# A change to a kernel

A Trainium2 kernel in Tile. Each change is traced through the code before it is run; then its result is given, and at the end why.

## The inputs

From the reference program:

~~~python
D_MODEL = 1024
BATCH = 1
SEQ = 512
DEPTH = 4
N_MIXERS = 3
RMS_EPS = 1e-6
LN_EPS = 1e-5
CONV_WIDTH = 3
SGU_CHUNK = 128
SGU_HALF = 2 * D_MODEL
SGU_GROUPS = 8
SGU_GROUP_DIM = SGU_HALF // SGU_GROUPS
RET_HEADS = 4
RET_QK_DIM = D_MODEL // RET_HEADS
RET_V_DIM = 2 * D_MODEL // RET_HEADS
RET_CHUNK = 128
ROPE_BASE = 10000.0
D_FF = -(-8 * D_MODEL // (3 * 256)) * 256
N_CONV = (DEPTH + 2) // 3
N_SGU = (DEPTH + 1) // 3
N_RET = DEPTH // 3
kernel_name = "hybrid_conv_sgu_retention_trunk"
_drawn_inputs = setup_inputs
def setup_inputs(seed: int = 0) -> dict:
    key = jax.random.key(seed)
    ks = jax.random.split(key, 20)
    f32 = jnp.float32
    nrm = lambda k, shape, scale: jax.random.normal(k, shape, f32) * scale
    D = D_MODEL
    return {
        "x": nrm(ks[0], (BATCH, SEQ, D), 1.0),
        "norm_mix_g": 1.0 + nrm(ks[1], (DEPTH, D), 0.01),
        "norm_ffn_g": 1.0 + nrm(ks[2], (DEPTH, D), 0.01),
        "final_norm_g": 1.0 + nrm(ks[3], (D,), 0.01),
        "conv_w_in": nrm(ks[4], (N_CONV, D, 3 * D), D ** -0.5),
        "conv_w": nrm(ks[5], (N_CONV, CONV_WIDTH, D), CONV_WIDTH ** -0.5),
        "conv_w_out": nrm(ks[6], (N_CONV, D, D), D ** -0.5),
        "sgu_w_in": nrm(ks[7], (N_SGU, D, 2 * SGU_HALF), D ** -0.5),
        "sgu_ln_g": 1.0 + nrm(ks[8], (N_SGU, SGU_HALF), 0.01),
        "sgu_ln_b": nrm(ks[9], (N_SGU, SGU_HALF), 0.01),
        "sgu_w_s": nrm(ks[10], (N_SGU, SGU_GROUPS, SGU_CHUNK, SGU_CHUNK), SGU_CHUNK ** -0.5),
        "sgu_b_s": 1.0 + nrm(ks[11], (N_SGU, SGU_GROUPS, SGU_CHUNK), 0.1),
        "sgu_w_out": nrm(ks[12], (N_SGU, SGU_HALF, D), SGU_HALF ** -0.5),
        "ret_w_in": nrm(ks[13], (N_RET, D, 6 * D), D ** -0.5),
        "ret_w_out": nrm(ks[14], (N_RET, 2 * D, D), (2 * D) ** -0.5),
        "ffn_w_gate": nrm(ks[15], (DEPTH, D, D_FF), D ** -0.5),
        "ffn_w_up": nrm(ks[16], (DEPTH, D, D_FF), D ** -0.5),
        "ffn_w_down": nrm(ks[17], (DEPTH, D_FF, D), D_FF ** -0.5),
    }
def setup_inputs(seed=0):
    import zlib
    import numpy as np
    out = dict(_drawn_inputs(seed))
    spreads = {}
    factors = {'norm_ffn_g': 4.336,
     'final_norm_g': 36.062,
     'sgu_ln_g': 64.0,
     'sgu_ln_b': 64.0,
     'sgu_b_s': 7.499}
    for name, (base, spread) in spreads.items():
        noise = np.random.default_rng([zlib.crc32(name.encode()), seed]).standard_normal(out[name].shape)
        drawn = base * np.exp(spread * noise) if base else spread * noise
        out[name] = __import__('jax').numpy.asarray(drawn.astype(out[name].dtype))
    for name, factor in factors.items():
        out[name] = (out[name] * factor).astype(out[name].dtype)
    return out
~~~

## The kernel

This version passes the check below.

~~~python
import math
from contextlib import ExitStack, contextmanager
from functools import partial
import numpy as np
import concourse.bacc as bacc
import concourse.bass as bass
import concourse.tile as tile
from concourse import mybir
from concourse.bass_utils import run_bass_kernel_spmd
F32 = mybir.dt.float32
F32R = mybir.dt.float32r
AF = mybir.ActivationFunctionType
ALU = mybir.AluOpType
PSUM = bass.MemoryType.PSUM
P = 128
D = 1024
T = 512
DEPTH = 4
NB = D // P
NT = T // P
FF = 2816
NF = FF // P
H = T // 2
FF_PARTS = ((0, 2), (2, 5), (5, 8), (8, 11))
SGU = 2048
GROUPS = 8
HEADS = 4
QK = 256
VD = 512
RMS_EPS = 1e-6
LN_EPS = 1e-5
LAG = 3
AHEAD = 4
class Kernel:
    def __init__(self, ctx, tc, a):
        self.tc, self.nc, self.a = tc, tc.nc, a
        pool = lambda name, bufs, **kw: ctx.enter_context(tc.tile_pool(name=name, bufs=bufs, **kw))
        self.const = pool("const", 1)
        self.xp = pool("xp", 1)
        self.opp = pool("opp", 16)
        self.raw = pool("raw", 4)
        self.wp = pool("wp", 4)
        self.tmp = pool("tmp", 3)
        self.mcp = pool("mcp", 4)
        self.small = pool("small", 1)
        self.mm = pool("mm", 6, space=PSUM)
        self.aux = pool("aux", 1, space=PSUM)
        self.rps = pool("rps", 1, space=PSUM)
        self.chunks, self.ready, self.next = [], {}, 0
        self.late = self.w7 = None
        self.held = []
    @contextmanager
    def dense(self):
        with (
            self.tc.tile_pool(name="w7", bufs=4, reuse_waits="tile") as self.w7,
            self.tc.tile_pool(name="sums", bufs=2, reuse_waits="tile") as self.sums,
            self.tc.tile_pool(name="hid", bufs=6, reuse_waits="tile") as self.hid,
        ):
            yield
        self.w7 = None
    @contextmanager
    def mixed(self):
        with self.tc.tile_pool(name="blk", bufs=29, reuse_waits="tile") as self.blk:
            yield
    def block(self, name, dt=F32):
        return self.blk.tile([P, T], dt, tag="blk", name=name)
    def pair(self, name, dt=F32R):
        return self.opp.tile([P, 2 * T], dt, tag="op", name=name)
    def temp(self, name, width=2 * T):
        return self.tmp.tile([P, width], F32, tag="tmp", name=name)
    def acc(self, name):
        return self.mm.tile([P, T], F32, tag="mm", name=name)
    def plan(self, src, nk, width):
        self.chunks.append((src, nk, width))
    def plan7(self, src):
        self.chunks.append((src, 0, 0))
    def prepare(self, i):
        nc = self.nc
        src, nk, width = self.chunks[i]
        if nk == 0:
            return self.prepare7(i)
        n = nk * width
        raw = self.raw.tile([P, n], F32, tag="raw", name=f"raw{i}")
        nc.sync.dma_start(raw, src)
        h = self.wp.tile([P, n], F32R, tag="h", name=f"wh{i}")
        nc.scalar.copy(h, raw)
        l = self.wp.tile([P, n], F32R, tag="l", name=f"wl{i}")
        nc.vector.tensor_sub(l, raw, h.bitcast(F32))
        return (h.rearrange("p (k m) -> p k m", k=nk), l.rearrange("p (k m) -> p k m", k=nk))
    def prepare7(self, i):
        nc = self.nc
        src = self.chunks[i][0]
        out = [[] for _ in range(8)]
        for half in range(2):
            raw = self.raw.tile([P, NB // 4, 4, P], F32, tag="raw", name=f"raw{i}{half}")
            nc.sync.dma_start(raw, src[half])
            sums = self.sums.tile([P, NB // 4, 4, P], F32, tag="sums", name=f"sums{i}{half}")
            a11, a12, a22, a21 = (raw[:, :, j] for j in range(4))
            s1, s2, s3, s4 = (sums[:, :, j] for j in range(4))
            nc.gpsimd.tensor_add(s1, a21, a22)
            nc.gpsimd.tensor_sub(s2, s1, a11)
            nc.gpsimd.tensor_sub(s4, a12, s2)
            nc.vector.tensor_sub(s3, a11, a21)
            for x, n, first, pool in ((raw, 3, 0, self.w7), (sums, 4, 3, self.wp)):
                h, l = (pool.tile([P, NB // 4, n, P], F32R, tag=part, name=f"w{part}{i}{half}{n}") for part in "hl")
                self.split(x[:, :, :n], h, l)
                for j in range(n):
                    out[first + j] += [(h[:, k, j], l[:, k, j]) for k in range(NB // 4)]
        return out
    def weights(self):
        i = self.next
        for j in range(i, min(i + AHEAD, len(self.chunks))):
            seven = self.chunks[j][1] == 0
            if j > i and seven and not self.w7:
                break
            if j not in self.ready:
                self.ready[j] = self.prepare(j)
            if j > i and seven:
                break
        self.next += 1
        return self.ready.pop(i)
    def split(self, src, h, l):
        self.nc.scalar.copy(h, src)
        self.nc.vector.tensor_sub(l, src, h.bitcast(F32))
    def split_block(self, src, name):
        h, l = self.block(name + "h", F32R), self.block(name + "l", F32R)
        self.split(src, h, l)
        return h, l
    def product(self, ps, terms, first=True, last=True, more=False):
        nc = self.nc
        seq = []
        for lh, ll, rh, rl in terms[:-1]:
            seq += [(lh, rh), (lh, rl)]
        seq += [(ll, rh) for lh, ll, rh, rl in terms[:-1]]
        lh, ll, rh, rl = terms[-1]
        seq += [(lh, rh), (lh, rl), (ll, rh)]
        for i, (x, y) in enumerate(seq):
            nc.tensor.matmul(
                ps, x, y, start=first and i == 0, stop=last and i == len(seq) - 1, skip_group_check=more
            )
    def columns(self, name, acts):
        ps = self.acc(name)
        nk = 0
        while nk < len(acts):
            h, l = self.weights()
            n = h.shape[1]
            self.product(
                ps,
                [(h[:, k], l[:, k], acts[nk + k][0], acts[nk + k][1]) for k in range(n)],
                nk == 0,
                nk + n == len(acts),
            )
            nk += n
        return ps
    def columns7(self, name, then, hold=False):
        nc = self.nc
        w = self.weights()
        c1, c5, c2 = (self.acc(name + n)[:, :H] for n in "152")
        m1, u2, m5 = (self.mcp.tile([P, H], F32, tag="mc", name=name + "m") for i in range(3))
        xs, xt = self.xs, self.xt
        def part(ps, slot, op, at, first):
            at = slice(at * H, (at + 1) * H)
            self.product(
                ps,
                [(*w[slot][k], o[0][:, at], o[1][:, at]) for k, o in enumerate(op)],
                first,
                more=not first,
            )
        part(c1, 0, xs, 1, True)
        nc.scalar.copy(m1, c1)
        part(c5, 3, xt, 0, True)
        nc.scalar.copy(m5, c5)
        self.finish(hold)
        y = self.temp(name + "y")
        part(c1, 4, xt, 1, False)
        nc.scalar.copy(u2, c1)
        part(c2, 1, xs, 3, True)
        nc.vector.tensor_add(y[:, H : 2 * H], c2, m1)
        part(c5, 6, xs, 2, False)
        nc.vector.tensor_add(y[:, :H], c5, u2)
        part(c1, 5, xt, 2, False)
        nc.vector.tensor_add(y[:, 2 * H : 3 * H], c1, m5)
        def end():
            part(c1, 2, xt, 3, False)
            self.held.append(partial(then, y, c1))
        self.late = end
    def finish(self, hold=False):
        end, self.late = self.late, None
        if end:
            end()
        if not hold:
            for then in self.held:
                then()
            self.held = []
    def rows(self, name, acts):
        out = [self.acc(f"{name}{c}") for c in range(NT)]
        nk = 0
        while nk < len(acts):
            h, l = self.weights()
            n = h.shape[1]
            for c in range(NT):
                t = slice(c * P, (c + 1) * P)
                self.product(
                    out[c],
                    [(acts[nk + k][0][:, t], acts[nk + k][1][:, t], h[:, k], l[:, k]) for k in range(n)],
                    nk == 0,
                    nk + n == len(acts),
                )
            nk += n
        return out
    def squares(self, src):
        nc = self.nc
        sq = self.temp("sq")
        nc.scalar.activation(sq, src, AF.Square)
        if self.sum is None:
            self.sum = self.small.tile([P, T], F32, tag="sum", name="sum", bufs=1)
            nc.gpsimd.tensor_scalar_add(sq[:, T:], sq[:, T:], RMS_EPS * D / P)
            nc.gpsimd.tensor_add(self.sum, sq[:, :T], sq[:, T:])
        else:
            nc.gpsimd.tensor_add(self.sum, self.sum, sq[:, :T])
            nc.gpsimd.tensor_add(self.sum, self.sum, sq[:, T:])
    def rsqrt(self, ps, out, t):
        nc = self.nc
        nc.scalar.sqrt(out, ps)
        nc.vector.reciprocal(out, out)
        nc.vector.tensor_mul(t, out, out)
        nc.vector.scalar_tensor_tensor(t, t, -0.5, ps, ALU.mult, ALU.mult)
        nc.vector.scalar_tensor_tensor(out, t, 1.5, out, ALU.add, ALU.mult)
    def scale_of(self, total, mean, r, t, parts=1):
        ps = self.aux.tile([P, T], F32, tag="aux", name="scale")
        self.tc.keep_in_program_order(self.nc.tensor.matmul(ps, mean, total, start=True, stop=True))
        for i in range(parts):
            s = slice(i * T // parts, (i + 1) * T // parts)
            self.rsqrt(ps[:, s], r[:, s], t[:, s])
        return r
    def scale_in_psum(self):
        t = self.hid.tile([P, 2 * T], F32, tag="hid", name="rs")
        r = self.scale_of(self.sum, self.mean_d, t[:, :T], t[:, T:])
        ps = self.rps.tile([P, T], F32, tag="r", name="rps")
        self.nc.scalar.copy(ps, r)
        r2 = self.small.tile([P, H], F32, tag="r2", name="r2")
        self.nc.vector.tensor_copy(r2, r[:, H:])
        return ps, r2
    def scale_of_tokens(self, total, name):
        nc = self.nc
        ps = self.aux.tile([P, NT], F32, tag="aux", name=name + "ps")
        for c in range(NT):
            nc.tensor.matmul(ps[:, c : c + 1], total[:, c * P : (c + 1) * P], self.mean_d[:, :1], start=True, stop=True)
        r = self.small.tile([P, NT], F32, tag="rtok", name=name)
        t = self.small.tile([P, NT], F32, tag="rt", name=name + "t")
        self.rsqrt(ps, r, t)
        return r
    def operand(self, k, g, seven):
        nc = self.nc
        x = self.x[k]
        h, l = self.pair(f"xh{k}"), self.pair(f"xl{k}")
        gm = lambda b: self.gain[:, g * NB + 2 * k + b : g * NB + 2 * k + b + 1]
        self.xs[k] = (h, l)
        for b in range(2):
            s = slice(b * T, (b + 1) * T)
            nc.scalar.mul(h[:, s], x[:, s], gm(b))
            nc.vector.scalar_tensor_tensor(l[:, s], x[:, s], gm(b), h[:, s].bitcast(F32), ALU.mult, ALU.subtract)
        if not seven:
            return
        xg, xt = self.temp("xg"), self.temp("xt")
        for b in range(2):
            s = slice(b * T, (b + 1) * T)
            nc.gpsimd.tensor_scalar(xg[:, s], x[:, s], gm(b), None, ALU.mult)
        q = lambda t, i: t[:, i * H : (i + 1) * H]
        b12, b11, b22, b21 = (q(xg, i) for i in range(4))
        t1, t2, t3, t4 = (q(xt, i) for i in range(4))
        nc.vector.tensor_sub(t1, b12, b11)
        nc.gpsimd.tensor_sub(t2, b22, t1)
        nc.vector.tensor_sub(t3, b22, b12)
        nc.gpsimd.tensor_sub(t4, b21, t2)
        th, tl = self.pair(f"th{k}"), self.pair(f"tl{k}")
        self.split(xt, th, tl)
        self.xt[k] = (th, tl)
    def blocks(self):
        return [(h[:, s], l[:, s]) for h, l in self.xs for s in (slice(0, T), slice(T, 2 * T))]
    def leave(self, acts, g, seven=False, final=True, midway=None):
        nc = self.nc
        if final:
            self.xs, self.xt, self.sum = [None] * (NB // 2), [None] * (NB // 2), None
        self.finish()
        for m in range(NB):
            ps = self.columns("out", acts)
            if midway and m == 2:
                midway()
            x = self.x[m // 2]
            s = slice(m % 2 * T, (m % 2 + 1) * T)
            nc.vector.tensor_add(x[:, s], ps, x[:, s])
            if final and m % 2:
                if g is not None:
                    self.operand(m // 2, g, seven)
                self.squares(x)
    def times(self, out, y, c, f):
        nc = self.nc
        n = 3 * H
        nc.vector.tensor_mul(out[:, :n], y[:, :n], f[:, :n])
        nc.vector.tensor_mul(out[:, n:], c, f[:, n:])
    def normed(self, y, c):
        nc = self.nc
        r, r2 = self.r
        nc.vector.tensor_mul(y[:, :T], y[:, :T], r)
        nc.vector.tensor_mul(y[:, T : T + H], y[:, T : T + H], r[:, :H])
        nc.vector.tensor_mul(y[:, T + H :], c, r2)
    def normed_again(self, y):
        y = y.rearrange("p (b t) -> p b t", b=2)
        self.nc.vector.tensor_mul(y, y, self.r[0].unsqueeze(1).broadcast_to([P, 2, T]))
    def ffn(self, i, g, seven):
        nc = self.nc
        self.r = before = None
        for lo, hi in FF_PARTS:
            hid = []
            gate = []
            def gated(y, c, gate=gate):
                if self.r is None:
                    self.r = self.scale_in_psum()
                self.normed(y, c)
                nc.scalar.activation(y, y, AF.Silu)
                self.normed_again(y)
                gate.append(y)
            def upped(y, c, gate=gate, hid=hid):
                self.times(y, y, c, gate.pop())
                h = self.hid.tile([P, 2 * T], F32R, tag="hid", name="hidh")
                l = self.hid.tile([P, 2 * T], F32R, tag="hid", name="hidl")
                self.split(y, h, l)
                hid.extend([(h[:, :T], l[:, :T]), (h[:, T:], l[:, T:])])
            for m in range(lo, hi):
                self.columns7("pg", gated)
                if before:
                    self.leave(before, g, seven, False)
                    before = None
                self.columns7("pu", upped, m == 0)
            before = hid
        self.finish()
        self.leave(hid, g, seven)
    def conv(self, j, g, seven):
        nc = self.nc
        self.r = None
        cw = self.conv_w
        acts, got = [], []
        def first(y, c):
            if self.r is None:
                self.r = self.scale_in_psum()
            self.normed(y, c)
            self.normed_again(y)
            got.append(y)
        def second(y, c):
            cz = got.pop()
            self.times(cz, y, c, cz)
            got.append((cz, y))
        def third(m, y, c):
            cz, o = got.pop()
            tap = lambda b, k: cw[:, (j * NB + 2 * m + b) * 3 + k : (j * NB + 2 * m + b) * 3 + k + 1]
            for b in range(2):
                s = b * T
                nc.scalar.mul(o[:, s : s + T], cz[:, s : s + T], tap(b, 2))
                for k in (1, 0):
                    d = 2 - k
                    nc.vector.scalar_tensor_tensor(
                        o[:, s + d : s + T], cz[:, s : s + T - d], tap(b, k), o[:, s + d : s + T], ALU.mult, ALU.add
                    )
            self.normed_again(o)
            self.times(y, y, c, o)
            h = self.hid.tile([P, 2 * T], F32R, tag="hid", name="yh")
            l = self.hid.tile([P, 2 * T], F32R, tag="hid", name="yl")
            self.split(y, h, l)
            acts.extend([(h[:, :T], l[:, :T]), (h[:, T:], l[:, T:])])
        for m in range(NB // 2):
            self.columns7("pc", first)
            self.columns7("pz", second, m == 0)
            self.columns7("pb", partial(third, m))
            if m == 1:
                self.leave(acts[:2], g, final=False)
        self.finish()
        self.leave(acts[2:], g, seven)
    def sgu(self, j, g, seven):
        nc, a = self.nc, self.a
        cg = SGU // T
        acts = self.blocks()
        v, rt = [], None
        stats = self.small.tile([P, NT, cg, 6], F32, tag="stats", name="stats")
        for q in range(cg):
            ps = self.rows("pv", acts)
            if rt is None:
                rt = self.scale_of_tokens(self.sum, "rt")
                r = self.scale_of(self.sum, self.mean_d, self.block("r"), self.temp("rs", T))
            v.append([])
            for c in range(NT):
                if c % 2 == 0:
                    two = self.pair("v", F32)
                t = two[:, c % 2 * T : (c % 2 + 1) * T]
                nc.scalar.activation(t, ps[c], AF.Gelu, scale=rt[:, c : c + 1])
                nc.vector.bn_stats(stats[:, c, q], t)
                v[q].append(t)
        mv = self.small.tile([P, NT, 2], F32, tag="mv", name="mv")
        for c in range(NT):
            nc.vector.bn_aggr(mv[:, c], stats[:, c])
        rstd = self.small.tile([P, NT], F32, tag="rstd", name="rstd")
        t = self.small.tile([P, NT], F32, tag="rt", name="rstdt")
        nc.vector.tensor_scalar(mv[:, :, 1], mv[:, :, 1], LN_EPS, None, ALU.add)
        self.rsqrt(mv[:, :, 1], rstd, t)
        def layer_norm(q):
            gb = self.temp("gb")
            lg, lb = gb[:, :T], gb[:, T:]
            s = slice(q * T, (q + 1) * T)
            nc.sync.dma_start(lg, a["sgu_ln_g"][j, s].partition_broadcast(P))
            nc.sync.dma_start(lb, a["sgu_ln_b"][j, s].partition_broadcast(P))
            for c in range(NT):
                t = v[q][c]
                nc.vector.tensor_scalar(t, t, mv[:, c, 0:1], rstd[:, c : c + 1], ALU.subtract, ALU.mult)
                nc.gpsimd.tensor_mul(t, t, lg)
                nc.vector.tensor_add(t, t, lb)
        ws, bs = [], []
        for k in range(2):
            w = self.block("ws")
            w4 = w.rearrange("p (g t) -> p g t", t=P)
            nc.sync.dma_start(w4, a["sgu_w_s"][j, :, 4 * k : 4 * k + 4, :])
            nc.gpsimd.affine_select(
                w4, w4, pattern=[[0, 4], [1, P]], compare_op=ALU.is_ge, fill=0.0, base=0, channel_multiplier=-1
            )
            ws.append(w)
            b = self.block("bs")
            nc.sync.dma_start(b, a["sgu_b_s"][j].rearrange("g t -> (g t)")[k * T : (k + 1) * T].partition_broadcast(P))
            bs.append(b)
        for half in range(2):
            us, u = [], []
            for n in range(NB + LAG):
                m = half * NB + n
                if n < NB:
                    ps = self.columns("pu", acts)
                    u.append(self.block("u"))
                    nc.vector.tensor_mul(u[n], ps, r)
                    nc.scalar.activation(u[n], u[n], AF.Gelu)
                if m % 4 == 0 and n < NB:
                    layer_norm(m // 4)
                if n < LAG:
                    continue
                m -= LAG
                grp = m * P // (SGU // GROUPS)
                at = slice((grp % 4) * P, (grp % 4 + 1) * P)
                col = slice((m % 4) * P, (m % 4 + 1) * P)
                ps = self.acc("ps")
                for c in range(NT):
                    nc.tensor.matmul(
                        ps[:, c * P : (c + 1) * P], v[m // 4][c][:, col], ws[grp // 4][:, at], start=True, stop=True
                    )
                s = self.temp("s", T)
                nc.vector.tensor_add(
                    s.rearrange("p (c t) -> p c t", c=NT),
                    ps.rearrange("p (c t) -> p c t", c=NT),
                    bs[grp // 4][:, at].unsqueeze(1).broadcast_to([P, NT, P]),
                )
                nc.vector.tensor_mul(s, s, u[n - LAG])
                us.append(self.split_block(s, "us"))
            self.leave(us, g, seven, half == 1)
    def retention(self, j, g, seven):
        nc, a = self.nc, self.a
        acts = self.blocks()
        cs = self.pair("cs", F32)
        cos, sin = cs[:, :T], cs[:, T:]
        rr = self.pair("rr", F32)
        nc.sync.dma_start(cos, a["cos"])
        nc.sync.dma_start(sin, a["sin"])
        mean_v = self.block("mean_v")[:, :P]
        nc.gpsimd.memset(mean_v, 1.0 / VD)
        r = rt = None
        y = []
        for hd in range(HEADS):
            rot = []
            for which in ("q", "k"):
                p1 = self.columns(which + "1", acts)
                if r is None:
                    r = self.scale_of(self.sum, self.mean_d, rr[:, :T], rr[:, T:])
                    rt = self.scale_of_tokens(self.sum, "rt")
                    nc.vector.tensor_mul(cos, cos, r)
                    nc.vector.tensor_mul(sin, sin, r)
                p2 = self.columns(which + "2", acts)
                t13, t24 = self.pair("t13", F32), self.temp("t24")
                t1, t3, t2, t4 = t13[:, :T], t13[:, T:], t24[:, :T], t24[:, T:]
                nc.vector.tensor_mul(t1, p1, cos)
                nc.vector.tensor_mul(t2, p2, sin)
                nc.vector.tensor_sub(t1, t1, t2)
                nc.vector.tensor_mul(t3, p2, cos)
                nc.vector.tensor_mul(t4, p1, sin)
                nc.vector.tensor_add(t3, t3, t4)
                h, l = self.pair(which + "h"), self.pair(which + "l")
                self.split(t13, h, l)
                rot.append([(t13[:, s], h[:, s], l[:, s]) for s in (slice(0, T), slice(T, 2 * T))])
            q, k = rot
            pv = self.rows("pv", acts)
            v = []
            for c in range(NT):
                t = self.block("v") if c == NT - 1 else self.temp("v", T)
                nc.scalar.mul(t, pv[c], rt[:, c : c + 1])
                v.append(t if c == NT - 1 else self.split_block(t, "v"))
            dec = self.block("dec")
            nc.sync.dma_start(dec, a["decay"][hd])
            sc = []
            for c in range(NT):
                n = T - c * P
                ps = self.acc("ps")
                key, qry = slice(c * P, (c + 1) * P), slice(c * P, T)
                if c < NT - 1:
                    self.product(
                        ps[:, :n],
                        [(k[b][1][:, key], k[b][2][:, key], q[b][1][:, qry], q[b][2][:, qry]) for b in range(2)],
                    )
                    t = self.temp("s", T)
                else:
                    for b in range(2):
                        nc.tensor.matmul(ps[:, :n], k[b][0][:, key], q[b][0][:, qry], start=b == 0, stop=b == 1)
                    t = self.block("s")
                nc.vector.tensor_mul(t[:, :n], ps[:, :n], dec[:, :n])
                if c < NT - 1:
                    h, l = self.block("sh", F32R), self.block("sl", F32R)
                    nc.scalar.copy(h[:, :n], t[:, :n])
                    nc.vector.tensor_sub(l[:, :n], t[:, :n], h[:, :n].bitcast(F32))
                    sc.append((h, l))
                else:
                    sc.append(t)
            gate = []
            for e in range(VD // P):
                gate.append(self.gate(acts, r))
                if e < VD // P - 2:
                    continue
                for f in range(3) if e == VD // P - 2 else [3]:
                    ps = self.acc("po")
                    col = slice(f * P, (f + 1) * P)
                    for c in range(NT - 1):
                        n = T - c * P
                        self.product(
                            ps[:, c * P :],
                            [(v[c][0][:, col], v[c][1][:, col], sc[c][0][:, :n], sc[c][1][:, :n])],
                            c == 0,
                            False,
                        )
                    nc.tensor.matmul(ps[:, T - P :], v[-1][:, col], sc[-1][:, :P], start=False, stop=True)
                    if f == 0:
                        osum = self.block("osum")
                        nc.scalar.activation(osum, ps, AF.Square)
                        nc.gpsimd.tensor_scalar_add(osum, osum, RMS_EPS * VD / P)
                    else:
                        sq = self.temp("osq", T)
                        nc.scalar.activation(sq, ps, AF.Square)
                        nc.gpsimd.tensor_add(osum, osum, sq)
                    nc.vector.tensor_mul(gate[f], ps, gate[f])
            ro = rr[:, T:]
            scale = partial(self.scale_of, osum, mean_v, ro, self.temp("rs", T))
            if y and hd < HEADS - 1:
                self.leave(y, g, seven, False, scale)
                y = []
            else:
                scale()
            for e in range(VD // P):
                nc.vector.tensor_mul(gate[e], gate[e], ro)
                y.append(self.split_block(gate[e], "y"))
        self.leave(y, g, seven)
    def gate(self, acts, r):
        ps = self.columns("pg", acts)
        t = self.block("gate")
        self.nc.vector.tensor_mul(t, ps, r)
        self.nc.scalar.activation(t, t, AF.Silu)
        return t
    def plan_down(self, i, lo, hi):
        for m in range(NB):
            self.plan(self.a["ffn_w_down"][i, m][:, 2 * lo * P : 2 * hi * P], 2 * (hi - lo), P)
    def run(self):
        nc, a = self.nc, self.a
        for i in range(DEPTH):
            j, kind = divmod(i, 3)
            if kind == 0:
                for pairs, lo, hi in (((0, 1), 0, 2), ((2, 3), 2, NB)):
                    for m in pairs:
                        for part in (1, 2, 0):
                            self.plan7(a["conv_w_in"][j, part * NB // 2 + m])
                    for m in range(NB):
                        self.plan(a["conv_w_out"][j, m][:, lo * P : hi * P], hi - lo, P)
            elif kind == 1:
                for q in range(4):
                    for c in range(4):
                        self.plan(a["sgu_w_v"][j, q, c], 2, T)
                for half in range(2):
                    for m in range(half * NB, half * NB + NB):
                        self.plan(a["sgu_w_u"][j, m], NB, P)
                    for m in range(NB):
                        self.plan(a["sgu_w_out"][j, m, half], NB, P)
            else:
                for hd in range(HEADS):
                    for base in (0, NB):
                        for b in range(2):
                            self.plan(a["ret_w_qk"][j, base + 2 * hd + b], NB, P)
                    for c in range(4):
                        self.plan(a["ret_w_v"][j, hd, c], 2, T)
                    for e in range(4):
                        self.plan(a["ret_w_g"][j, 4 * hd + e], NB, P)
                    if 0 < hd < HEADS - 1:
                        for m in range(NB):
                            self.plan(a["ret_w_out"][j, m][:, (hd - 1) * VD : hd * VD], VD // P, P)
                for m in range(NB):
                    self.plan(a["ret_w_out"][j, m][:, (HEADS - 2) * VD :], 2 * VD // P, P)
            for m in range(NF // 2):
                self.plan7(a["ffn_w_gate"][i, m])
                for lo, hi in FF_PARTS:
                    if hi == m:
                        self.plan_down(i, lo, hi)
                self.plan7(a["ffn_w_up"][i, m])
            self.plan_down(i, *FF_PARTS[-1])
        half = NB // 2
        self.x = [self.xp.tile([P, 2 * T], F32, name=f"x{k}") for k in range(half)]
        self.xs, self.xt, self.sum = [None] * half, [None] * half, None
        self.gain = self.const.tile([P, (2 * DEPTH + 1) * NB], F32, name="gain")
        self.conv_w = self.const.tile([P, 2 * NB * 3], F32, name="conv_w")
        for k in range(half):
            nc.scalar.dma_start(
                self.x[k].rearrange("p (b t) -> p b t", b=2),
                a["x"][2 * k * P : 2 * (k + 1) * P, :].rearrange("(b p) t -> p b t", b=2),
            )
            if k == 0:
                nc.scalar.dma_start(self.gain, a["gain"])
        nc.scalar.dma_start(self.conv_w, a["conv_w"])
        self.mean_d = self.const.tile([P, P], F32, name="mean_d")
        nc.gpsimd.memset(self.mean_d, 1.0 / D)
        for k in range(half):
            self.operand(k, 0, True)
        for k in range(half):
            self.squares(self.x[k])
        with self.dense():
            self.conv(0, 1, True)
            self.ffn(0, 2, False)
        with self.mixed():
            self.sgu(0, 3, True)
        with self.dense():
            self.ffn(1, 4, False)
        with self.mixed():
            self.retention(0, 5, True)
        with self.dense():
            self.ffn(2, 6, True)
            self.conv(1, 7, True)
            self.ffn(3, None, False)
        two = self.temp("r")
        r = self.scale_of(self.sum, self.mean_d, two[:, :T], two[:, T:], 2)
        for m in range(NB):
            gm = self.gain[:, 2 * DEPTH * NB + m : 2 * DEPTH * NB + m + 1]
            o = self.temp("fin", T)
            x = self.x[m // 2][:, m % 2 * T : (m % 2 + 1) * T]
            nc.vector.scalar_tensor_tensor(o, x, gm, r, ALU.mult, ALU.mult)
            nc.sync.dma_start(a["out"][m * P : (m + 1) * P, :], o)
def columns_by_two(w):
    n, k, m = w.shape
    w = w.reshape(n, 2, k // (4 * P), 2, P, m // (2 * P), 2, P).transpose(0, 5, 1, 4, 2, 6, 3, 7)
    return np.ascontiguousarray(w.reshape(n, m // (2 * P), 2, P, k // (4 * P), 4, P)[..., [0, 1, 3, 2], :])
def columns_first(w, parts=1):
    n, k, m = w.shape
    w = w.reshape(n, parts, k // P // parts, P, m // P, P).transpose(0, 4, 1, 3, 2, 5)
    w = w.reshape(n, m // P, parts, P, k // parts)
    return np.ascontiguousarray(w[:, :, 0] if parts == 1 else w)
def rows_first(w):
    n, k, m = w.shape
    w = w.reshape(n, k // (2 * P), 2, P, m // T, T).transpose(0, 4, 1, 3, 2, 5)
    return np.ascontiguousarray(w.reshape(n, m // T, k // (2 * P), P, 2 * T))
def tables():
    f = np.float32
    half = QK // 2
    inv = (f(10000.0) ** (-(np.arange(half, dtype=f) / f(half)))).astype(f)
    ang = np.arange(T, dtype=f)[None, :] * inv[:, None]
    lg = np.log(1.0 - 2.0 ** (-5.0 - np.arange(HEADS, dtype=np.float64)))
    diff = np.arange(T)[None, :] - np.arange(P)[:, None]
    dec = np.where(diff[None] >= 0, np.exp(np.maximum(diff, 0)[None] * lg[:, None, None]), 0.0) * QK**-0.5
    return np.cos(ang).astype(f), np.sin(ang).astype(f), dec.astype(f)
def by_partition(v):
    v = np.asarray(v)
    return np.ascontiguousarray(v.reshape(-1, P).T)
def kernel(**inputs):
    i = {k: np.asarray(v) for k, v in inputs.items()}
    cos, sin, dec = tables()
    gain = np.concatenate(
        [np.stack([i["norm_mix_g"], i["norm_ffn_g"]], 1).reshape(2 * DEPTH, D), i["final_norm_g"][None]]
    )
    cw = i["conv_w"].transpose(0, 2, 1).reshape(2, NB, P, 3).transpose(2, 0, 1, 3).reshape(P, -1)
    ret = i["ret_w_in"]
    arrays = {
        "x": np.ascontiguousarray(i["x"][0].T),
        "gain": by_partition(gain),
        "conv_w": np.ascontiguousarray(cw),
        "conv_w_in": columns_by_two(i["conv_w_in"]),
        "conv_w_out": columns_first(i["conv_w_out"]),
        "sgu_w_u": columns_first(i["sgu_w_in"][:, :, :SGU]),
        "sgu_w_v": rows_first(i["sgu_w_in"][:, :, SGU:]),
        "sgu_ln_g": i["sgu_ln_g"],
        "sgu_ln_b": i["sgu_ln_b"],
        "sgu_w_s": np.ascontiguousarray(i["sgu_w_s"].transpose(0, 3, 1, 2)),
        "sgu_b_s": i["sgu_b_s"],
        "sgu_w_out": columns_first(i["sgu_w_out"], 2),
        "ret_w_qk": columns_first(ret[:, :, : 2 * D]),
        "ret_w_v": rows_first(ret[:, :, 2 * D : 4 * D]),
        "ret_w_g": columns_first(ret[:, :, 4 * D :]),
        "ret_w_out": columns_first(i["ret_w_out"]),
        "ffn_w_gate": columns_by_two(i["ffn_w_gate"]),
        "ffn_w_up": columns_by_two(i["ffn_w_up"]),
        "ffn_w_down": columns_first(i["ffn_w_down"]),
        "cos": cos,
        "sin": sin,
        "decay": dec,
    }
    nc = bacc.Bacc("TRN2", target_bir_lowering=False, num_devices=1)
    aps, feed = {}, {}
    for name, v in arrays.items():
        feed[f"in_{name}"] = v
        aps[name] = nc.dram_tensor(f"in_{name}", v.shape, mybir.dt.from_np(v.dtype), kind="ExternalInput").ap()
    aps["out"] = nc.dram_tensor("out", (D, T), F32, kind="ExternalOutput").ap()
    with tile.TileContext(nc) as tc, ExitStack() as ctx:
        Kernel(ctx, tc, aps).run()
    res = run_bass_kernel_spmd(nc, [feed], core_ids=[0])
    return np.ascontiguousarray(np.asarray(res.results[0]["out"]).T)[None]
~~~

## The check

Each version is built for the chip and then run in the instruction-level simulator with its race detector on. The run must end, and the outputs must be finite and agree with the reference within bounds. A version can fail by a data race, a semaphore race, a deadlock, NaN or inf, wrong values, a read of memory that it has not written, or a refusal by the build. The simulator fills memory that was never written with NaN and refuses most reads of bytes that still belong to an earlier tile. Tile gives a tile its slot at its first write; tiles of one tag take their slots in the order in which the code first writes them, while other ready work may be reordered; a deadlock over slots is found when the kernel is built.

## Change 1, to the kernel above

~~~diff
--- before.py
+++ after.py
@@ -72,8 +72,8 @@
         return self.mm.tile([P, T], F32, tag="mm", name=name)
     def plan(self, src, nk, width):
         self.chunks.append((src, nk, width))
-    def plan7(self, src):
-        self.chunks.append((src, 0, 0))
+    def plan7(self, src, plain=False):
+        self.chunks.append((src, 0, plain))
     def prepare(self, i):
         nc = self.nc
         src, nk, width = self.chunks[i]
@@ -89,11 +89,17 @@
         return (h.rearrange("p (k m) -> p k m", k=nk), l.rearrange("p (k m) -> p k m", k=nk))
     def prepare7(self, i):
         nc = self.nc
-        src = self.chunks[i][0]
+        src, _, plain = self.chunks[i]
         out = [[] for _ in range(8)]
         for half in range(2):
             raw = self.raw.tile([P, NB // 4, 4, P], F32, tag="raw", name=f"raw{i}{half}")
             nc.sync.dma_start(raw, src[half])
+            if plain:
+                h, l = (self.wp.tile([P, NB // 4, 4, P], F32R, tag=part, name=f"w{part}{i}{half}") for part in "hl")
+                self.split(raw, h, l)
+                for j in range(4):
+                    out[j] += [(h[:, k, j], l[:, k, j]) for k in range(NB // 4)]
+                continue
             sums = self.sums.tile([P, NB // 4, 4, P], F32, tag="sums", name=f"sums{i}{half}")
             a11, a12, a22, a21 = (raw[:, :, j] for j in range(4))
             s1, s2, s3, s4 = (sums[:, :, j] for j in range(4))
@@ -184,6 +190,22 @@
             part(c1, 2, xt, 3, False)
             self.held.append(partial(then, y, c1))
         self.late = end
+    def columns4(self, name, then, hold=False):
+        nc = self.nc
+        w = self.weights()
+        self.finish(hold)
+        out = []
+        for even, odd in ((0, 1), (3, 2)):
+            ps = self.acc(name)
+            terms = []
+            for k, (h, l) in enumerate(self.xs):
+                terms += [(*w[even][k], h[:, :T], l[:, :T]), (*w[odd][k], h[:, T:], l[:, T:])]
+            self.product(ps, terms)
+            out.append(ps)
+        y = self.hid.tile([P, 2 * T], F32, tag="hid", name=name + "y")
+        nc.scalar.copy(y[:, :T], out[0])
+        nc.scalar.copy(y[:, T : T + H], out[1][:, :H])
+        self.held.append(partial(then, y, out[1][:, H:]))
     def finish(self, hold=False):
         end, self.late = self.late, None
         if end:
@@ -219,6 +241,17 @@
         else:
             nc.gpsimd.tensor_add(self.sum, self.sum, sq[:, :T])
             nc.gpsimd.tensor_add(self.sum, self.sum, sq[:, T:])
+    def last_squares(self, m, src):
+        nc = self.nc
+        sq = self.temp("sq", T)
+        nc.scalar.activation(sq, src, AF.Square)
+        if m == 0:
+            self.sum = self.small.tile([P, T], F32, tag="sum", name="sum")
+            nc.gpsimd.tensor_scalar_add(self.sum, sq, RMS_EPS * D / P)
+        elif m < NB - 1:
+            nc.gpsimd.tensor_add(self.sum, self.sum, sq)
+        else:
+            self.last = sq
     def rsqrt(self, ps, out, t):
         nc = self.nc
         nc.scalar.sqrt(out, ps)
@@ -253,19 +286,27 @@
     def operand(self, k, g, seven):
         nc = self.nc
         x = self.x[k]
-        h, l = self.pair(f"xh{k}"), self.pair(f"xl{k}")
-        gm = lambda b: self.gain[:, g * NB + 2 * k + b : g * NB + 2 * k + b + 1]
-        self.xs[k] = (h, l)
+        h, l = self.xs[k] = self.pair(f"xh{k}"), self.pair(f"xl{k}")
+        if seven:
+            xg = self.gained(k, g)
+            self.split(xg, h, l)
+            self.operand_sums(k, xg)
+            return
+        for b in range(2):
+            s, gm = slice(b * T, (b + 1) * T), self.gain_of(g, 2 * k + b)
+            nc.scalar.mul(h[:, s], x[:, s], gm)
+            nc.vector.scalar_tensor_tensor(l[:, s], x[:, s], gm, h[:, s].bitcast(F32), ALU.mult, ALU.subtract)
+    def gain_of(self, g, m):
+        return self.gain[:, g * NB + m : g * NB + m + 1]
+    def gained(self, k, g):
+        xg = self.temp("xg")
         for b in range(2):
             s = slice(b * T, (b + 1) * T)
-            nc.scalar.mul(h[:, s], x[:, s], gm(b))
-            nc.vector.scalar_tensor_tensor(l[:, s], x[:, s], gm(b), h[:, s].bitcast(F32), ALU.mult, ALU.subtract)
-        if not seven:
-            return
-        xg, xt = self.temp("xg"), self.temp("xt")
-        for b in range(2):
-            s = slice(b * T, (b + 1) * T)
-            nc.gpsimd.tensor_scalar(xg[:, s], x[:, s], gm(b), None, ALU.mult)
+            self.nc.scalar.mul(xg[:, s], self.x[k][:, s], self.gain_of(g, 2 * k + b))
+        return xg
+    def operand_sums(self, k, xg):
+        nc = self.nc
+        xt = self.temp("xt")
         q = lambda t, i: t[:, i * H : (i + 1) * H]
         b12, b11, b22, b21 = (q(xg, i) for i in range(4))
         t1, t2, t3, t4 = (q(xt, i) for i in range(4))
@@ -273,9 +314,8 @@
         nc.gpsimd.tensor_sub(t2, b22, t1)
         nc.vector.tensor_sub(t3, b22, b12)
         nc.gpsimd.tensor_sub(t4, b21, t2)
-        th, tl = self.pair(f"th{k}"), self.pair(f"tl{k}")
+        th, tl = self.xt[k] = self.pair(f"th{k}"), self.pair(f"tl{k}")
         self.split(xt, th, tl)
-        self.xt[k] = (th, tl)
     def blocks(self):
         return [(h[:, s], l[:, s]) for h, l in self.xs for s in (slice(0, T), slice(T, 2 * T))]
     def leave(self, acts, g, seven=False, final=True, midway=None):
@@ -290,9 +330,10 @@
             x = self.x[m // 2]
             s = slice(m % 2 * T, (m % 2 + 1) * T)
             nc.vector.tensor_add(x[:, s], ps, x[:, s])
-            if final and m % 2:
-                if g is not None:
-                    self.operand(m // 2, g, seven)
+            if final and g is None:
+                self.last_squares(m, x[:, s])
+            elif final and m % 2:
+                self.operand(m // 2, g, seven)
                 self.squares(x)
     def times(self, out, y, c, f):
         nc = self.nc
@@ -336,7 +377,7 @@
             before = hid
         self.finish()
         self.leave(hid, g, seven)
-    def conv(self, j, g, seven):
+    def conv(self, j, g, seven, start=False):
         nc = self.nc
         self.r = None
         cw = self.conv_w
@@ -369,9 +410,17 @@
             self.split(y, h, l)
             acts.extend([(h[:, :T], l[:, :T]), (h[:, T:], l[:, T:])])
         for m in range(NB // 2):
-            self.columns7("pc", first)
-            self.columns7("pz", second, m == 0)
-            self.columns7("pb", partial(third, m))
+            if start and m == 0:
+                self.columns4("pc", first)
+                self.columns4("pz", second, True)
+                for k in range(NB // 2):
+                    self.operand_sums(k, self.gained(k, 0))
+                for k in range(NB // 2):
+                    self.squares(self.x[k])
+            else:
+                self.columns7("pc", first)
+                self.columns7("pz", second, m == 0)
+            self.columns7("pb", partial(third, m), start and m == 0)
             if m == 1:
                 self.leave(acts[:2], g, final=False)
         self.finish()
@@ -575,7 +624,7 @@
                 for pairs, lo, hi in (((0, 1), 0, 2), ((2, 3), 2, NB)):
                     for m in pairs:
                         for part in (1, 2, 0):
-                            self.plan7(a["conv_w_in"][j, part * NB // 2 + m])
+                            self.plan7(a["conv_w_in"][j, part * NB // 2 + m], i == m == 0 and part > 0)
                     for m in range(NB):
                         self.plan(a["conv_w_out"][j, m][:, lo * P : hi * P], hi - lo, P)
             elif kind == 1:
@@ -614,21 +663,19 @@
         self.gain = self.const.tile([P, (2 * DEPTH + 1) * NB], F32, name="gain")
         self.conv_w = self.const.tile([P, 2 * NB * 3], F32, name="conv_w")
         for k in range(half):
-            nc.scalar.dma_start(
+            nc.sync.dma_start(
                 self.x[k].rearrange("p (b t) -> p b t", b=2),
                 a["x"][2 * k * P : 2 * (k + 1) * P, :].rearrange("(b p) t -> p b t", b=2),
             )
             if k == 0:
-                nc.scalar.dma_start(self.gain, a["gain"])
-        nc.scalar.dma_start(self.conv_w, a["conv_w"])
+                nc.sync.dma_start(self.gain, a["gain"])
+                self.ready[0] = self.prepare(0)
+            self.operand(k, 0, False)
+        nc.sync.dma_start(self.conv_w, a["conv_w"])
         self.mean_d = self.const.tile([P, P], F32, name="mean_d")
         nc.gpsimd.memset(self.mean_d, 1.0 / D)
-        for k in range(half):
-            self.operand(k, 0, True)
-        for k in range(half):
-            self.squares(self.x[k])
         with self.dense():
-            self.conv(0, 1, True)
+            self.conv(0, 1, True, True)
             self.ffn(0, 2, False)
         with self.mixed():
             self.sgu(0, 3, True)
@@ -640,13 +687,23 @@
             self.ffn(2, 6, True)
             self.conv(1, 7, True)
             self.ffn(3, None, False)
+        ps = self.aux.tile([P, T], F32, tag="aux", name="scale")
+        nc.tensor.matmul(ps, self.mean_d, self.sum, start=True, stop=False)
+        nc.tensor.matmul(ps, self.mean_d, self.last, start=False, stop=True)
         two = self.temp("r")
-        r = self.scale_of(self.sum, self.mean_d, two[:, :T], two[:, T:], 2)
+        r, t = two[:, :T], two[:, T:]
+        for s in (slice(0, H), slice(H, T)):
+            self.rsqrt(ps[:, s], r[:, s], t[:, s])
         for m in range(NB):
-            gm = self.gain[:, 2 * DEPTH * NB + m : 2 * DEPTH * NB + m + 1]
-            o = self.temp("fin", T)
-            x = self.x[m // 2][:, m % 2 * T : (m % 2 + 1) * T]
-            nc.vector.scalar_tensor_tensor(o, x, gm, r, ALU.mult, ALU.mult)
+            if m % 2 == 0:
+                two = self.pair("fin", F32)
+            s = slice(m % 2 * T, (m % 2 + 1) * T)
+            o, x, gm = two[:, s], self.x[m // 2][:, s], self.gain_of(2 * DEPTH, m)
+            if m in (1, 4):
+                nc.scalar.mul(o, x, gm)
+                nc.gpsimd.tensor_mul(o, o, r)
+            else:
+                nc.vector.scalar_tensor_tensor(o, x, gm, r, ALU.mult, ALU.mult)
             nc.sync.dma_start(a["out"][m * P : (m + 1) * P, :], o)
 def columns_by_two(w):
     n, k, m = w.shape
~~~

### Trace

1. The diff in order.
 - `plan7` stores a `plain` flag as the third field of a chunk.
 - `prepare7` gains a plain branch: tags `raw`, `h`, `l`, without `sums` or `w7`.
 - `columns4` is new: two `mm` banks and one `hid` tile.
 - `last_squares` is new: tags `tmp` and `sum`, attribute `self.last`.
 - `operand` is split into `gain_of`, `gained` and `operand_sums`: tags `op`, `tmp`.
 - `leave` calls `last_squares` when `g is None`.
 - `conv` gains `start`; trip 0 uses `columns4` twice, then builds the sums and squares.
 - The plan marks two chunks plain. `run` moves the input loads to `nc.sync` and calls `prepare(0)` early.
 - The tail has two matmuls in `aux`, and outputs in tag `op`, two of them through GpSimd.

2. Which chunks are plain? The flag is `i == m == 0 and part > 0`, with parts in order 1, 2, 0. Chunks 0 and 1 are plain and chunk 2 is not. Trip 0 consumes chunk 0 in `columns4("pc")`, chunk 1 in `columns4("pz")` and chunk 2 in `columns7("pb")`. Kinds and consumers agree. `weights` tests `chunks[j][1] == 0`, which the flag does not touch.

3. Does `prepare(0)` before `dense()` touch a pool that is not open? The plain branch does `continue` before `self.sums.tile`, and only uses `self.raw` and `self.wp`, opened in `__init__`. `self.ready[0]` is then found by `if j not in self.ready`. At i=0, j=1 passes `not self.w7` inside `dense`, is prepared, and the loop breaks.

4. `wp` slots: chunk 0 takes two of four per tag, chunk 1 the other two. Chunk 2 is prepared in `weights()` of `columns4("pz")`, after all `pc` matmuls have been written, so its two slots come from chunk 0. Chunk 3 is prepared in `columns7("pb")`, after the `pz` matmuls. Each tile is 2*4*128*4 = 4096 bytes, the existing width. No wait points forward.

5. Are slots 0, 1, 3, 2 matched to the right rows? `columns_by_two` transposes to (column block, row block), and reorders `[0, 1, 3, 2]`: slot 0 is column 0 row 0, slot 1 column 0 row 1, slot 2 column 1 row 1, slot 3 column 1 row 0. The pairs `(0, 1)` and `(3, 2)` are (row 0, row 1) for columns 0 and 1. Row 0 meets `h[:, :T]`, row 1 `h[:, T:]`. List index k = 2*half + kk, and feature block 2k+row is the one `xs[k]` holds. The product is the plain matrix product.

6. The layout of `y`: `y[:, :T]` takes output block 0, `y[:, T:T+H]` the first half of block 1, and c is `out[1][:, H:]`. `normed` fills `y[:, T+H:]` from c; `times` reads only `y[:, :n]` with n=3H before using c. In `third`, `o` is the `pz` tile, and the `tap(b, 2)` multiply rewrites all of it before any read. So the unwritten quarter is never read.

7. Order of the held callbacks. `columns4("pc")` leaves held = [first]. `columns4("pz", second, True)` calls `finish(True)`: late is None, nothing runs, held = [first, second]. `columns7("pb", ..., True)` again runs nothing and sets late. Trip 1's `columns7("pc")` calls `finish()`: `end` appends third, then first, second, third run. `self.r` is None in first, so `scale_in_psum` reads `self.sum`, which four `squares` calls wrote before `pb`. `acts` has two entries by `leave(acts[:2], ...)` at m=1.

8. PSUM pressure: could the six `mm` slots block? Tiles: pc0, pc1, pz0, pz1, then pb's c1, c5, c2, then trip 1's c1 and c5 before `finish`. pc0 and pz0 end at their scalar copies; pb's c5 and c2 end at its vector adds. Held until `finish`: pc1, pz1, pb c1. With trip 1's c1 and c5 that is five of six. A strict ring would place trip 1's c1 on pc1; but before the change the seventh tile, pb's c1, would equally land on pc's c1, still held, and that kernel passes. `aux` and `rps` are separate pools.

9. `hid`, six slots: pc y, pz y, `rs`, then yh and yl make five. All but yh, yl end with `third` of trip 0, before trip 1's pair. `tmp`, three slots: xg, xt and sq are released by reads written straight after them; pb's y is the only held one, and ends in `third` before trip 1's y is first written. Both fit.

10. Tag `op`, sixteen slots: four `operand(k, 0, False)` calls take eight, four `operand_sums` eight more. All old reads come before `leave` builds the next, after `self.finish()`. `h, l = self.xs[k] = ...` stores the tuple and unpacks it. In `seven` calls the source is now `xg`; h plus l still represents x times gain. `self.xt` is complete before `columns7("pb")` binds it.

11. The moved loads: x, gain and conv_w are tile writes, read later under the same handles; Tile derives the waits whichever queue issues them. `mean_d` is set before `conv` uses it.

12. `last_squares`: m=0 writes `sum` with the eps term, m=1..6 add, m=7 keeps `self.last`. Only `final and g is None` reaches it, hence the last `leave`. `small` has one buffer; the old sum was read in `ffn(3)`'s scale, long before. Partition terms of RMS_EPS*D/P times 1/D over 128 rows give eps once.

13. Tail matmuls: `start=True, stop=False`, then `start=False, stop=True`, same bank and columns. The Trainium skill's PSUM page says the first clears the written bits over the bank and the next adds. No other group uses `aux` then. Dropping `keep_in_program_order` lets the first run early, in its own bank, waiting on GpSimd adds that do not need later PE work from it. The two write the same tile, so Tile tracks their order. `self.last` holds one `tmp` slot, `two` a second.

14. Outputs: `pair("fin", F32)` takes four `op` slots, all earlier ones dead. For m=1 and 4, ScalarE writes o, GpSimd multiplies by r, both SBUF, so the PSUM ban for GpSimd is not touched. `two` is rebound only after r and t are views. `gain_of(8, m)` is the column formerly used.

15. Weighing: no step left a fault. The riskiest new access is the deferred read of `out[1][:, H:]` while trip 1 opens two banks; five live banks of six closes it. The forecast is a pass.

Verdict before the run: it passes the check (chance of passing: 88 in 100).

### Result

The version passed the check.

## Why change 1 passed

A near version deadlocked:

~~~text
DeadlockException: Deadlock detected!
Tile wh403_482 (needed by I-484, InstTensorCopy from kernel.py::129) is waiting for a slot of tag 'h' of pool 'w7' (bufs=4); all of that tag's slots are held by wh203_219, wh213_234, wh303_367, wh313_382.
Tile xt_298 (needed by I-299, InstTensorTensor from kernel.py::313) is waiting for a slot of tag 'tmp' of pool 'tmp' (bufs=3); all of that tag's slots are held by pcy_209, pzy_292, xg_295.
Tile raw6_764 (needed by I-765, InstDMACopy from kernel.py::84) is waiting for a slot of tag 'raw' of pool 'raw' (bufs=4); all of that tag's slots are held by raw40_475, raw41_490, raw50_633, raw51_648.
[cut]
~~~

From that version to this one:

~~~diff
--- before.py
+++ after.py
@@ -203,5 +203,5 @@
             self.product(ps, terms)
             out.append(ps)
-        y = self.temp(name + "y")
+        y = self.hid.tile([P, 2 * T], F32, tag="hid", name=name + "y")
         nc.scalar.copy(y[:, :T], out[0])
         nc.scalar.copy(y[:, T : T + H], out[1][:, :H])
~~~

The tightest place is tag `tmp`, with three slots, in trip 0 of `conv`. `first`, `second` and `third` are only held there and run at trip 1's `finish()`, so the two `columns4` results stay live through `operand_sums`, which needs `xg` and `xt` together. `y = self.hid.tile([P, 2 * T], F32, tag="hid", name=name + "y")` moves both results to `hid`. That tag has six slots, of which the two results, `rs`, yh and yl take at most five. `tmp` then carries only `xg`, `xt`, `sq` and later pb's y.

The near version had `y = self.temp(name + "y")`. Its message shows tmp held by pcy_209, pzy_292 and xg_295 while xt_298 waits. pcy and pzy are released only by the held callbacks, which come after `xt` in the code. `first` also needs `self.sum`, built by the `squares` calls that follow the sums.

The other two lines of the message are likely consequences. Chunk 2's weights (wh203_219, wh213_234) wait for pb's products, which need `self.xt`. So chunk 4's wh403_482 gets no `w7` slot, and the raw tiles back up. The rule, that a slot is kept until its tile's last reader, comes from the code and the message.

On a chip. No chip run of this version is shown, and a pass in the simulator leaves that open.

The trace in hindsight. The forecast was right. Step 9 decided it: it counts `hid` at five of six and leaves `tmp` to `xg`, `xt`, `sq` and pb's y, which is first written after the sums. Step 7 supplies the order of the callbacks that this rests on. Step 15 names the deferred read of `out[1][:, H:]` as the riskiest place. Its five live banks of six recount correctly, but the near version broke on the tmp slots of step 9. Step 8 compares trip 1's c1 with pb's c1 in the passing kernel; the pass agrees with that. The pass settles the open points on `aux`, `op` and the early `prepare(0)`: those over slots and open pools when the kernel was built, the rest for the simulator only.

To carry over. When a change defers the callbacks that read a tile and puts new work before them, count the slots of each tag that the held tiles and the new work share, up to the point where the callbacks run.
